# A change to a kernel

A Trainium2 kernel in raw Bass. Each change is traced through the code before it is run; then its result is given, and at the end why.

## The inputs

From the reference program:

~~~python
D_MODEL = 1024
BATCH = 1
SEQ = 256
DEPTH = 2
N_EVEN = (DEPTH + 1) // 2
N_ODD = DEPTH // 2
D_FF = 2816
N_MOD = 9
EPS = 1e-6
ATT_HEADS = 4
ATT_QK_DIM = 64
ATT_V_DIM = 2 * ATT_QK_DIM
QK_COLS = ATT_HEADS * 2 * ATT_QK_DIM
ATT_WIDTH = ATT_HEADS * ATT_V_DIM
Q_BLOCK = 128
POOL_WINDOWS = (2, 4, 8, 16)
POOL_GROUPS = len(POOL_WINDOWS)
POOL_WIDTH = D_MODEL // 2
POOL_GROUP_DIM = POOL_WIDTH // POOL_GROUPS
AB_IN_WIDTH = 2 * QK_COLS + ATT_WIDTH + POOL_WIDTH
MIX_WIDTH = ATT_WIDTH + POOL_WIDTH
CONV_WIDTH = D_MODEL
CONV_K = 3
DN_HEADS = 4
DN_HEAD_DIM = 128
DN_KEY_DIM = DN_HEADS * DN_HEAD_DIM
DN_VAL_DIM = DN_HEADS * DN_HEAD_DIM
DN_CONV = 4
DN_CHUNK = 64
CV_CHANNELS = 512
CV_KERNEL = 31
MLA_HEADS = 4
MLA_Q_LORA = 384
MLA_KV_LORA = 256
MLA_NOPE = 128
MLA_ROPE = 64
MLA_V = 128
ATTN_BLOCK = 128
ROPE_THETA = 10000.0
N_BRANCHES = 3
DEEPNORM_ALPHA = (2 * DEPTH) ** 0.25
DEEPNORM_BETA = (8 * DEPTH) ** -0.25
NORM_EPS = 1e-5
D_IN = sum(IN_SIZES)
def setup_inputs(seed=0):
    out = dict(first_inputs(seed))
    for name, value in second_inputs(seed + 1).items():
        if name != "x":
            out[name + "_2"] = value
    return out
def setup_inputs(seed=0):
    import zlib
    import numpy as np
    out = dict(_drawn_inputs(seed))
    spreads = {}
    factors = {'qk_norm_g': 3.956,
     'lambda_q1': 8.0,
     'lambda_q2': 2.885,
     'subln_g': 2.708,
     'b_gate_2': 8.0,
     'dn_a_log_2': 4.011,
     'dn_dt_bias_2': 3.927,
     'dn_norm_w_2': 8.0,
     'cv_glu_b_2': 8.0,
     'cv_dw_b_2': 8.0,
     'cv_ln_g_2': 8.0,
     'cv_ln_b_2': 8.0,
     'cv_b_pw2_2': 8.0,
     'mla_q_norm_w_2': 8.0,
     'mla_w_uq_2': 2.761,
     'mla_kv_norm_w_2': 8.0}
    for name, (base, spread) in spreads.items():
        noise = np.random.default_rng([zlib.crc32(name.encode()), seed]).standard_normal(out[name].shape)
        drawn = base * np.exp(spread * noise) if base else spread * noise
        out[name] = jnp.asarray(drawn.astype(out[name].dtype))
    for name, factor in factors.items():
        out[name] = (out[name] * factor).astype(out[name].dtype)
    return out
~~~

## The kernel

This version passes the check below. Parts that the changes do not touch are left out, as marked.

~~~python
import math
from contextlib import ExitStack
import concourse.bass as bass
from concourse import mybir
F32 = mybir.dt.float32
F32R = mybir.dt.float32r
BF16 = mybir.dt.bfloat16
I32 = mybir.dt.int32
ALU = mybir.AluOpType
ACT = mybir.ActivationFunctionType
AX = mybir.AxisListType.X
ds = bass.ds
P = 128
T = 256
TT = T // P
D = 1024
KT = D // P
DFF = 2816
PAIRS = DFF // 256
RING = 3
CH = 2048
HEADS = 4
QK_DIM = 64
A_EPS = 1e-6
# ... lines 25 to 41 left out
KR_AB = 72
# ... lines 43 to 47 left out
def block_kernel(nc, a, out):
    keep = ExitStack()
    with keep:
# ... lines 51 to 60 left out
        y_hi = sb("y_hi", [P, KT, T], F32R)
        y_lo = sb("y_lo", [P, KT, T], F32R)
        work = sb("work", [P, KT, T])
# ... lines 64 to 67 left out
        ident = sb("ident", [P, P])
# ... lines 69 to 73 left out
        ident_b = sb("ident_b", [P, P], BF16)
        cmask_b = sb("cmask_b", [P, P], BF16)
# ... lines 76 to 82 left out
        probs = sb("probs", [P, 2, 2, T])
        weights = sb("weights", [P, T])
        turned = sb("turned", [P, 2, P])
        sums = sb("sums", [P, 8, 2])
        negmax = sb("negmax", [P, 8, 2])
        recips = sb("recips", [P, 8, 2])
# ... lines 89 to 122 left out
        inv_count = carve(4, T)
        pool_w = carve(4, P)
# ... lines 125 to 127 left out
        a_cols = carve(85)
# ... lines 129 to 141 left out
        qk = carve(8, T)
        v_tok = carve(TT, 512)
# ... lines 144 to 184 left out
        par = flat(out_sb)
# ... lines 186 to 192 left out
        ps = keep.enter_context(nc.psum_tensor("ps", [P, 8, 512], F32))
# ... lines 194 to 238 left out
        y_hi_ready = sem("y_hi_ready")
        y_lo_ready = sem("y_lo_ready")
        at_scores = sem("at_scores")
        at_max = sem("at_max")
        at_probs = sem("at_probs")
        at_weights = sem("at_weights")
        at_turned = sem("at_turned")
        at_copied = sem("at_copied")
        at_out = sem("at_out")
        hd_sq = sem("hd_sq")
# ... lines 249 to 254 left out
        pooled = sem("pooled")
        pool_mm = sem("pool_mm")
# ... lines 257 to 339 left out
            return [j for j in range(width) if (m0 + j) % 3 == 2]
        def ordered_blocks(grp):
            return gate_blocks(grp) + col_blocks(grp)
        def gates_before(grp):
            return 2 * sum(len(gate_blocks(g)) for g in range(1, grp))
        def landing(grp, u):
            n = GROUPS[grp][2] + u
# ... lines 347 to 352 stand in the diff
            return 6 + 3 * l + j
        def at_half(c, t, half):
            return 4 * c + (2 * t + half + 1)
        def acc_count(c, t):
            return (0, 0, 2, 3, 5, 7, 8)[c] + (t + 1)
        def acc_count_b(l, j, t):
            return l * 5 + (10 + (0, 2, 3)[j] + t + 1)
# ... lines 360 to 374 left out
        def _(sp):
# ... lines 376 to 380 left out
            def load(src, kt, wait=True):
                s = slot_free(wait)
                n = src.shape[-1]
                dst = raw[s][:, 0:kt * n].rearrange("p (k n) -> p k n", k=kt)
                if kt > 1:
                    sp.dma_start(dst[:, kt // 2:kt, :], src[:, kt // 2:kt, :]).then_inc(landed[s], 16)
                    sp.dma_start(dst[:, 0:kt // 2, :], src[:, 0:kt // 2, :]).then_inc(landed[s], 16)
                else:
                    sp.dma_start(dst[:, :, 0:n // 2], src[:, :, 0:n // 2]).then_inc(landed[s], 16)
                    sp.dma_start(dst[:, :, n // 2:n], src[:, :, n // 2:n]).then_inc(landed[s], 16)
                at.n += 1
            def load_gu(wg, wu, start, half, wait=True):
                s = slot_free(wait)
                dst = raw[s][:].rearrange("p (k n) -> p k n", k=4)
                ks = slice(4 * half, 4 * half + 4)
                sp.dma_start(dst[:, :, 0:256], cols_of(wg, start)[:, ks, :]).then_inc(landed[s], 16)
                sp.dma_start(dst[:, :, 256:512], cols_of(wu, start)[:, ks, :]).then_inc(landed[s], 16)
# ... lines 398 to 411 left out
            def ffn_rest(wg, wu, wd, c, gains=None):
# ... lines 413 to 427 left out
                src = rows_of(wd, PAIRS - 1)
                dst = raw_d.rearrange("p (k n) -> p k n", k=2)
                sp.dma_start(dst[:, 0:1, :], src[:, 0:1, :]).then_inc(d_landed, 16)
                sp.dma_start(dst[:, 1:2, :], src[:, 1:2, :]).then_inc(d_landed, 16)
# ... lines 432 to 434 left out
            def ln_gains(l, j):
                for i, part in enumerate("gb"):
                    sp.dma_start(gain_shift[:, i, :], bc(a[f"ln{j + 1}_{part}_2"][ds(l, 1), :], (P, D)))\
# ... lines 438 to 447 left out
            def mix_a1():
                w = a["w_in_c"][0]
                for part in (1, 2, 0):
                    load(cols_of(w, part * D), KT)
                base = at.turns
                with sp.Fori(0, 3) as j:
                    at.turns = base + j
                    for part in (1, 2, 0):
                        load(cols_of(w, j * 256 + (part * D + 256)), KT)
# ... lines 457 to 461 left out
            def load_kr_ab(w):
                s = slot_free(True)
                dst = raw[s][:, 0:KT * KR_AB].rearrange("p (k n) -> p k n", k=KT)
                sp.dma_start(dst[:, :, 0:64], cols_of(w, C_KR, 64)).then_inc(landed[s], 16)
                sp.dma_start(dst[:, :, 64:KR_AB], cols_of(w, C_AB, 8)).then_inc(landed[s], 16)
# ... lines 467 to 475 left out
            for lo_, hi_, src in rows:
                sp.dma_start(a_rows[lo_:hi_, :], src).then_inc(params_in, 16)
# ... lines 478 to 525 left out
        def _(pool):
# ... lines 527 to 581 left out
            pool.dma_start(pool_w[:, :, :], a["pool_w"].rearrange("o g c d -> c (o g) d")).then_inc(params2_in, 16)
# ... lines 583 to 600 left out
            def windows():
                pool.wait_ge(evac, 8)
                for n, width in enumerate(WINDOWS):
                    half = width // 2
                    src = u_in if n == 0 else win[(n + 1) % 2]
                    dst = win[n % 2]
# ... lines 607 to 612 left out
                last.then_inc(pooled, 1)
# ... lines 614 to 708 left out
        def _(pe):
            at = Place()
            def take(j=0):
                pe.wait_ge(lo_ready, at.count(-j) + 1)
                return (at.n + j) % RING
            def used(last):
                last.then_inc(chunk_used, 1)
                at.n += 1
# ... lines 717 to 720 left out
            def cols_chunk(bank, vh, vl, kt=KT, n=256, waits=None, order=None, first=0):
# ... lines 722 to 725 left out
                for m in range(n // P):
                    dst = ps[:, bank + m // 2, T * (m % 2):T * (m % 2) + T]
# ... lines 728 to 765 left out
            def turn_hid(tiles):
                for t in tiles:
                    for k in range(2):
                        at_ = (2 * t + k) * P
                        last = pe.transpose(ps[:, 2, at_:at_ + P], hid[:, at_:at_ + P], ident[:])
# ... lines 771 to 786 left out
            def ffn(f, c, src, src_next, grp=None, params=None):
# ... lines 788 to 792 left out
                def pair(i, first=False, with_gates=False):
                    s = take()
# ... lines 795 to 797 left out
                    used(gate_up(s, 0, 1))
# ... lines 799 to 801 left out
                    s = take()
                    gate_up(s, 1, 0).then_inc(gu_ready, 1)
                    used(gate_up(s, 1, 1))
                    if with_gates:
                        gates(1)
                    s = take()
                    pe.wait_ge(hid_lo_ready, f * 12 + i)
                    down(*rows_in(s), 0, first)
                    used(down(*rows_in(s), 1, first))
                    if with_gates:
                        gates(2)
                s0 = take()
                x_ready(c, 0, 0)
                gate_up(s0, 0, 0)
                turn_x(c, 1, src)
                s1 = take(1)
# ... lines 818 to 820 left out
                used(gate_up(s0, 0, 1))
                x_ready(c, 1, 1)
                used(gate_up(s1, 1, 1))
# ... lines 824 to 835 left out
                sa = take()
# ... lines 837 to 840 left out
                sb_ = take(1)
# ... lines 842 to 845 left out
                sd = take(2)
# ... lines 847 to 850 left out
                used(gate_up(sa, 0, 1))
# ... lines 852 to 857 left out
                used(gate_up(sb_, 1, 1))
                used(down(*rows_in(sd), 1))
# ... lines 860 to 867 left out
            def mixer_start(c, src):
                repeat_last(20)
                turn_x(c, 1, src)
                repeat_last(22)
                x_ready(c, 1, 1)
            def out_rows(s, ks, t, first=False, final=False):
                xs = slice(t * P, t * P + P)
                return to_model(*rows_in(s, len(ks)), [y_hi[:, k, xs] for k in ks], [y_lo[:, k, xs] for k in ks],
                                t, first, final)
            def head_sums(tiles, src, bank, ready, value):
                pe.wait_ge(ready, value)
                for i in range(tiles):
                    for t in range(TT):
                        c = i * TT + t
                        last = pe.matmul(ps[:, bank, c:c + 1], src[:, i, t * P:t * P + P], ones[:, 0:1],
                                         start=True, stop=True)
                last.then_inc(hd_stats, 1)
            def head_rows(call, n, bank):
                pe.wait_ge(hd_diag, call + 1)
                for i in range(0, n, 4):
# ... lines 888 to 907 stand in the diff
                    pe.wait_ge(at_copied, item0 + (it + 1))
                    dst = ps[:, h // 2, T * (h % 2) + P * b:T * (h % 2) + P * b + P]
                    for kt in range(b + 1):
# ... lines 911 to 923 stand in the diff
            pe.transpose(ps[:, 0, 0:85], a_rows[:], ident[0:85, 0:85])
            pe.transpose(ps[:, 0, 128:200], b_rows[:, 0, :], ident[0:72, 0:72])
            pe.transpose(ps[:, 0, 256:328], b_rows[:, 1, :], ident[0:72, 0:72]).then_inc(rows_turned, 1)
            def first_sums(m, src, rhs, first=False):
                for t in range(KT):
                    last = pe.matmul(ps[:, 2, KT * m + t:KT * m + t + 1], src[:, t * P:t * P + P], rhs,
                                     start=(first and t == 0), stop=True, skip_group_check=True)
# ... lines 931 to 943 left out
            def mix_a0():
                for j in range(8):
                    bank = j % 3
                    if j >= 3:
                        pe.wait_ge(evac, j - 2)
                    if j in (4, 5):
                        s = take()
# ... lines 951 to 954 left out
                        for t in range(TT):
                            for i in range(4):
                                k = 4 * (j - 4) + i
                                xs = slice(t * P, t * P + P)
                                last = split_mm(ps[:, 1 + t, :], x_hi[:, k, xs], x_lo[:, k, xs], h[:, i, :],
                                                lw[:, i, :], k == 0, k == KT - 1)
                        used(last)
                    else:
                        cols_chunk(bank, x_hi, x_lo)
                    if j == 5:
                        pe.wait_ge(evac, 4)
                        for i in range(8):
                            for t in range(TT):
                                c = (i * TT + t) * 2
                                last = pe.matmul(ps[:, 4, c:c + 2], work[:, i, t * P:t * P + P], half_sel[:],
                                                 start=True, stop=True)
                        last.then_inc(hd_stats, 1)
                pe.wait_ge(hd_diag, 1)
                for i in range(16):
                    last = pe.matmul(ps[:, 4 + i // 4, (i % 4) * P:(i % 4) * P + P], bc_half[:, i, :], ident[:],
                                     start=True, stop=True)
# ... lines 976 to 1004 stand in the diff
                out_rows(s3, (2, 3), 0, final=True).then_inc(acc_ready, 1)
                used(out_rows(s1, (6, 7), 1))
                used(out_rows(s2, (0, 1), 1))
                turn_x(2, 0, xn)
                used(out_rows(s3, (2, 3), 1, final=True))
            def mix_a1():
                def turn(j, first):
                    if not first:
                        pe.wait_ge(c_copied, j)
                    cols_chunk(0, x_hi, x_lo)
                    if not first:
                        pe.wait_ge(cx_read, j)
                    cols_chunk(1, x_hi, x_lo)
                    if not first:
# ... lines 1019 to 1028 left out
                s0 = take()
                pe.wait_ge(y_lo_ready, 5)
                out_rows(s0, (0, 1), 0, first=True)
                used(out_rows(s0, (0, 1), 1, first=True))
                slots = [take(j) for j in range(2)]
                for j in range(2):
                    pe.wait_ge(y_lo_ready, 6 + j)
                    out_rows(slots[j], (2 * j + 2, 2 * j + 3), 0)
                slots.append(take(2))
                pe.wait_ge(y_lo_ready, 8)
                out_rows(slots[2], (6, 7), 0, final=True).then_inc(acc_ready, 1)
                for j in range(2):
                    used(out_rows(slots[j], (2 * j + 2, 2 * j + 3), 1))
                turn_x(5, 0, xn)
                used(out_rows(slots[2], (6, 7), 1, final=True))
# ... lines 1044 to 1053 left out
            def mix_b(l):
# ... lines 1055 to 1061 left out
                s = take()
# ... lines 1063 to 1067 left out
                used(last)
                proj(3)
                pe.wait_ge(kr_out, l + 1)
                for t in range(TT):
                    last = pe.transpose(ps[:, 3, T + KR_AB * t:T + KR_AB * t + KR_AB], kr_ab[:, t * P:t * P + P],
                                        ident[0:KR_AB, 0:KR_AB])
# ... lines 1074 to 1077 left out
                head_sums(8, work, 3, qkv_act, l * 6 + 4)
                for g in range(7, 9):
                    proj(g)
                head_rows(call_h(l, 0), 16, 4)
# ... lines 1082 to 1088 left out
                for i in range(8):
                    last = pe.matmul(ps[:, 6 + i // 4, (i % 4) * P:(i % 4) * P + P], diag[:, 8 + i, :], ident[:],
# ... lines 1091 to 1095 left out
                for c in range(2):
                    for h in range(HEADS):
                        kc = qkv[:, 4 + h, c * P:c * P + P]
                        pe.matmul(ps[:, 4 + c, h * P:h * P + P], kc, kc, start=True, stop=True)
                for c in range(2):
                    for h in range(HEADS):
# ... lines 1102 to 1108 left out
                for c in range(2):
                    for h in range(HEADS):
                        pe.transpose(ps[:, 4 + c, h * P:h * P + P], qkv[:, 4 + h, c * P:c * P + P], ident[:])
                for c in range(2):
                    for h in range(HEADS):
                        last = pe.transpose(ps[:, 6 + c, h * P:h * P + P], qkv[:, 8 + h, c * P:c * P + P], ident[:])
# ... lines 1115 to 1117 left out
                def half(h):
                    return [(i, slice((i % 4) * P, (i % 4) * P + P)) for i in range(4 * h, 4 * h + 4)]
                pe.wait_ge(e_first, l + 1)
                pe.wait_ge(evac, evac0 + 15)
                for h in range(2):
                    pe.matmul(ps[:, 2 + h, :], ident[:], emat[:, 4 * h:4 * h + 4, :], start=True, stop=True,
                              skip_group_check=True)
                pe.wait_ge(tok_done, l + 1)
                for h in range(2):
                    for i, cs in half(h):
                        last = pe.matmul(ps[:, 6 + h, cs], emat[:, i, :], ident[:], start=(i % 4 == 0), stop=True,
                                         skip_group_check=True)
                    last.then_inc(d_mm, 1)
                for s in range(1, LEVELS):
# ... lines 1132 to 1141 left out
                    if s + 1 < LEVELS:
                        for h in range(2):
                            parts_ready(h)
                            for i, cs in half(h):
                                last = pe.matmul(ps[:, 6 + h, cs], emat[:, i, :], tmat[:, i, :], start=False, stop=True,
                                                 skip_group_check=True)
                            last.then_inc(d_mm, 1)
                    for h in range(2):
                        if s + 1 == LEVELS:
                            parts_ready(h)
                        for i, cs in half(h):
                            last = pe.matmul(ps[:, 2 + h, cs], tmat[:, i, :], emat[:, i, :], start=False, stop=True,
                                             skip_group_check=True)
# ... lines 1155 to 1160 left out
                for h in range(HEADS):
# ... lines 1162 to 1166 left out
                for h in range(HEADS):
# ... lines 1168 to 1171 left out
                for h in range(HEADS):
# ... lines 1173 to 1175 left out
                for h in range(HEADS):
                    dst = ps[:, 6 + h // 2, T * (h % 2):T * (h % 2) + T]
                    pe.matmul(dst[:, 0:P], u_sb[:, h, :], qk_dec[:, h, :], start=True, stop=True)
                    pe.matmul(dst[:, P:T], s_state[:, h, :], q_dec[:, h, :], start=True, stop=False)
                    last = pe.matmul(dst[:, P:T], u_sb[:, 4 + h, :], qk_dec[:, 4 + h, :], start=False, stop=True)
                last.then_inc(o_mm, 1)
                proj(18)
                head_sums(4, work, 3, hd_sq, sq_at(l, 0))
                proj(19)
                head_rows(call_h(l, 1), 8, 4)
                proj(20)
                def branch(j, first):
                    for c in range(2):
                        cols_chunk(4 + 2 * c, y_hi, y_lo, kt=4, n=512, first=first,
# ... lines 1190 to 1194 left out
                pe.wait_ge(hd_sq, sq_at(l, 1))
                for i in range(4):
                    for t in range(TT):
                        pe.matmul(ps[:, 3, t:t + 1], work[:, 4 + i, t * P:t * P + P], ones[:, 0:1],
                                  start=(i == 0 and t == 0), stop=(i == 3), skip_group_check=True)
                        last = pe.matmul(ps[:, 3, 2 + t:3 + t], conv[:, i, t * P:t * P + P], ones[:, 0:1],
                                         start=False, stop=(i == 3), skip_group_check=True)
                last.then_inc(hd_stats, 1)
                proj(23)
                head_rows(call_h(l, 2), 4, 3)
# ... lines 1205 to 1207 left out
                pe.wait_ge(hd_sq, sq_at(l, 2))
                for i in range(5):
                    for t in range(TT):
                        c = t if i < 3 else 2 + t
                        last = pe.matmul(ps[:, 3, c:c + 1], work[:, i, t * P:t * P + P], ones[:, 0:1],
                                         start=(i == 0 and t == 0), stop=(i in (2, 4)), skip_group_check=True)
                last.then_inc(hd_stats, 1)
                proj(25)
                head_rows(call_h(l, 3), 4, 3)
# ... lines 1217 to 1220 left out
                for h in range(HEADS):
# ... lines 1222 to 1224 left out
                for h in range(HEADS):
# ... lines 1226 to 1234 left out
                for h in range(HEADS):
                    for k in range(2):
                        pe.matmul(ps[:, 6 + h // 2, T * (h % 2):T * (h % 2) + T], ukv[:, k, 256 * h:256 * h + P],
                                  low[:, 3 + k, :], start=(k == 0), stop=(k == 1))
                ukv_v = ukv[:].rearrange("p k (h n) -> p k h n", h=HEADS)
                pe.wait_ge(rope_done, l + 1)
                for t in range(TT):
                    for k in range(2):
                        last = pe.matmul(ps[:, 4 + t, :], low[:, 3 + k, t * P:t * P + P], ukv_v[:, k, :, P:2 * P],
                                         start=(k == 0), stop=(k == 1))
                last.then_inc(mla_mm, 1)
# ... lines 1246 to 1253 stand in the diff
                              skip_group_check=True)
                attention(l * 8 + 8, 1, score, v_mla)
                branch(2, 4)
                def y_pair(i):
                    pe.wait_ge(y_lo_ready, call_y(l, 6) + (i + 1))
                slots = [take(j) for j in range(2)]
                y_pair(0)
                for j in range(2):
                    out_rows(slots[j], (j,), 0, first=j == 0)
                slots.append(take(2))
                y_pair(1)
                out_rows(slots[2], (2, 3), 0)
                y_pair(2)
                for j in range(2):
                    used(out_rows(slots[j], (j,), 1, first=j == 0))
                slots.append(take(1))
                out_rows(slots[3], (4, 5), 0)
                slots.append(take(2))
                y_pair(3)
                out_rows(slots[4], (6, 7), 0, final=True).then_inc(acc_ready, 1)
                for j in (2, 3):
                    used(out_rows(slots[j], (2 * j - 2, 2 * j - 1), 1))
                turn_x(border_b(l, 1), 0, xt)
                used(out_rows(slots[4], (6, 7), 1, final=True))
            with pe.Fori(0, 2) as l:
                at.turns = l * LAYER_TURNS
                at.n = B0
                def turn_params():
                    pe.wait_ge(lay_rows, l * (11 * 16) + 11 * 16)
                    pe.transpose(ps[:, 3, 256:380], rows3[:], ident[0:124, 0:124])
                    pe.transpose(ps[:, 3, 0:58], rows1[:], ident[0:58, 0:58])
                    pe.transpose(ps[:, 3, 128:176], rows2[:], ident[0:48, 0:48]).then_inc(lay_turned, 1)
# ... lines 1286 to 1291 left out
        def _(act):
# ... lines 1293 to 1295 left out
            def convert():
# ... lines 1297 to 1300 left out
                f(w_hi[s][:, 0:n], raw[s][:, 0:n], ACT.Copy).then_inc(hi_ready, 1)
                at.n += 1
            def ahead(n):
                while at.n < min(n, limit[0]):
                    convert()
# ... lines 1306 to 1311 left out
            def normed(c, t):
                act.wait_ge(rstd_ready, 2 * c + t + 1)
                for half in range(2):
                    cols = slice(512 * half, 512 * half + 512)
                    f(xn[:, t, cols], xt[:, t, cols], ACT.Copy, scale=n_rstd[:, t:t + 1]).then_inc(h_ready, 1)
            def turned_x(t, half):
                return ps[:, 4 + 2 * t + half, :].rearrange("p (k n) -> p k n", k=4)
            def modulated(c, t):
                act.wait_ge(mod_ready, mod_group(c) + 1)
                for half in range(2):
                    act.wait_ge(xt_done, at_half(c, t, half))
                    for i in range(4):
                        k = 4 * half + i
                        last = f(x_fm[:, t, k, :], turned_x(t, half)[:, i, :], ACT.Identity,
                                 bias=mod[:, 3 * c, k:k + 1], scale=norm_col[:, c, k:k + 1])
                    last.then_inc(w_ready, 1)
            def rounded_x(c, t):
                for half in range(2):
                    act.wait_ge(xt_done, at_half(c, t, half))
                    f(x_hi[:, 4 * half:4 * half + 4, t * P:t * P + P], turned_x(t, half), ACT.Copy).then_inc(x_hi_ready, 1)
            def ffn(f_no, b, back, front=None, back_next=None):
# ... lines 1333 to 1338 left out
                def hid_rounded(count, tiles):
                    act.wait_ge(hid_turned, f_no * 12 + count)
                    t0, n = tiles[0], len(tiles)
                    f(hid_hi[:, t0:t0 + n, :, :], ps[:, 2, 2 * P * t0:2 * P * (t0 + n)]
                      .rearrange("p (t k n) -> p t k n", t=n, k=2), ACT.Copy).then_inc(hid_hi_ready, 1)
# ... lines 1344 to 1362 left out
                f(d_hi, raw_d, ACT.Copy).then_inc(d_hi_ready, 1)
# ... lines 1364 to 1379 left out
                    front[0](1)
                    front[1](1)
            act.wait_ge(cols_ready, 1)
            f(c_act[:], a_cols[:, 77:85], ACT.Silu).then_inc(c_ready, 1)
            def exps(it, item0, heads, scale):
                act.wait_ge(at_max, item0 + (it + 1))
                if it >= 2:
# ... lines 1387 to 1406 stand in the diff
            def y_round(count0, made, src, pair):
                act.wait_ge(y_made, made)
                f(y_hi[:, 2 * pair:2 * pair + 2, :], src[:, 2 * pair:2 * pair + 2, :], ACT.Copy)\
                    .then_inc(y_hi_ready, 1)
            def mix_a0(b):
                for j in range(8):
                    ahead(b + j + 3)
                    chunk_done(b + j)
                    src = ps[:, j % 3, :].rearrange("p (k n) -> p k n", k=2)
                    if j < 4:
                        f(qk[:, 2 * j:2 * j + 2, :], src, ACT.Copy)
                        f(work[:, 2 * j:2 * j + 2, :], src, ACT.Square).then_inc(evac, 1)
                    elif j == 5:
                        f(v_tok[:, 0, :], ps[:, 1, :], ACT.Copy).then_inc(evac, 1)
                        f(v_tok[:, 1, :], ps[:, 2, :], ACT.Copy).then_inc(evac, 1)
# ... lines 1422 to 1438 stand in the diff
                for j in range(4):
                    n = b + 3 * j
                    chunk_done(n)
                    if j:
                        act.wait_ge(cx_read, j)
                    f(c_sb[:], ps[:, 0, :].rearrange("p (k n) -> p k n", k=2), ACT.Copy).then_inc(c_copied, 1)
                    ahead(n + 6)
                    y_round(4, 2 + j + 1, work, j)
                    if j == 2:
                        act.wait_ge(rope_conv, 1)
                        f(sin_t[:], angle, ACT.Sin)
                        f(cos_t[:], angle, ACT.Sin, scale=0.5).then_inc(rope_sin, 1)
# ... lines 1451 to 1476 left out
            f(lam[:, 1:3], ps[:, 2, 400:402], ACT.Exp).then_inc(lam_exp, 1)
# ... lines 1478 to 1488 left out
            def mix_b(l):
                n0 = B_MIX
                def bank(g):
# ... lines 1492 to 1495 left out
                def act_qkv(g):
# ... lines 1497 to 1499 left out
                    if g < 4:
                        act.drain()
                        last = f(work[:, 2 * g:2 * g + 2, :], pair, ACT.Square)
                    last.then_inc(qkv_act, 1)
                def gate_out(g):
# ... lines 1505 to 1508 left out
                    for i in range(2):
                        m = 2 * j + i
                        last = f(gate[:, m, :], bank(g)[:, T * i:T * i + T], ACT.Sigmoid,
                                 bias=cols1[:, CB_GATE + 8 * br + m:CB_GATE + 8 * br + m + 1])
                    last.then_inc(evac, 1)
                for g in range(6):
# ... lines 1515 to 1517 left out
                    f(stage[:], bank(g), ACT.Copy)
                    for i in range(2):
                        t = 2 * g + i
                        last = f(qkv[:, t, :], bank(g)[:, T * i:T * i + T], ACT.Copy, scale=cols2[:, 36 + t:37 + t])
                    last.then_inc(evac, 1)
                    act_qkv(g)
                    if g == 2:
                        ahead(n0 + 6)
                        chunk_done(n0 + 3)
                        f(k_rope[:], ps[0:64, 3, 0:T], ACT.Copy)
                        f(kr_ab, ps[0:KR_AB, 3, 0:T], ACT.Copy).then_inc(kr_out, 1)
                    if g == 3:
                        act.wait_ge(ab_mm, l + 1)
                        f(ab[:], ps[:, 3, T:T + TT * KR_AB].rearrange("p (t n) -> p t n", t=TT)[:, :, 64:KR_AB], ACT.Copy)\
                            .then_inc(ab_copied, 1)
                    if g == 4:
                        act.wait_ge(ab_in, l + 1)
                        f(gl[:, 2, :], gl[:, 1, :], ACT.Exp)
                        f(gl[:, 3, :].rearrange("p (t h) -> p t h", t=TT), ab[:, :, 4:8], ACT.Exp, scale=-1.0)
                        f(gl[:, 4, 0:4], head_par[:, 0, :], ACT.Exp).then_inc(ab_exp, 1)
                for g in (6, 7):
                    arrived(g)
                    f(z_act[:, 2 * (g - 6):2 * (g - 6) + 2, :], bank(g).rearrange("p (k n) -> p k n", k=2), ACT.Silu)\
                        .then_inc(evac, 1)
                for g in range(8, 12):
# ... lines 1543 to 1547 left out
                    for i in range(2):
                        t = 2 * p + i
                        c = CB_GLU + 4 * gated + t
                        last = f(sig[:, i, :] if gated else glu[:, t, :], bank(g)[:, T * i:T * i + T],
# ... lines 1552 to 1554 left out
                f(emat[:], emat[:], ACT.Exp)
                f(gl[:, 8, 0:4], gcol[:, 4:8], ACT.Exp)
                f(gl[:, 8, 4:8], gl[:, 11, 0:4], ACT.Exp)
                f(q_dec[:], ps[:, 5, :].rearrange("p (h n) -> p h n", h=HEADS), ACT.Exp)
                f(tmat[:], ps[:, 6:8, :].rearrange("p b (h n) -> p (b h) n", n=P), ACT.Copy, scale=-1.0)\
                    .then_inc(dec_exp, 1)
                def low_out(g):
                    arrived(g)
                    f(low[:, g - 12, :], bank(g)[:, 0:T], ACT.Copy).then_inc(evac, 1)
# ... lines 1564 to 1578 left out
                f(wt[:], ps[:, 6, :].rearrange("p (h n) -> p h n", n=P), ACT.Copy).then_inc(u_copied, 1)
# ... lines 1580 to 1582 left out
                f(work[:, 0:4, :], two_banks(6), ACT.Square).then_inc(hd_sq, 1)
# ... lines 1584 to 1592 left out
                f(work[:, 4:8, :], conv[:], ACT.Square).then_inc(hd_sq, 1)
                gate_out(22)
                ahead(n0 + 29)
                for i in range(2):
# ... lines 1597 to 1601 left out
                    f(y_hi[:, 4 + 2 * i:6 + 2 * i, :], work[:, 4 + 2 * i:6 + 2 * i, :], ACT.Copy).then_inc(y_hi_ready, 1)
# ... lines 1603 to 1605 left out
                f(work[:, 0:5, :], low[:], ACT.Square).then_inc(hd_sq, 1)
# ... lines 1607 to 1610 left out
                f(q_rope[:], ps[0:64, 6:8, :].rearrange("p b (k n) -> p (b k) n", k=2), ACT.Copy).then_inc(mla_sb, 1)
# ... lines 1612 to 1614 left out
                f(v_mla[:], ps[:, 4:6, :], ACT.Copy).then_inc(mla_sb, 1)
                gate_out(28)
                attention(l * 8 + 8, 1, 192 ** -0.5)
                for i in range(2):
                    src = ps[:, i, :].rearrange("p (k n) -> p k n", k=2)
                    f(work[:, 4 + 2 * i:6 + 2 * i, :], src, ACT.Copy)
                    f(y_hi[:, 4 + 2 * i:6 + 2 * i, :], src, ACT.Copy).then_inc(y_hi_ready, 1)
# ... lines 1622 to 1644 left out
        def _(dve):
# ... lines 1646 to 1654 left out
            def ahead(n):
                while at.n < min(n, limit[0]):
                    convert()
# ... lines 1658 to 1738 left out
            def ada_summed(grp, i):
                last = v.tensor_reduce(ada_red[:, i, :], turn_row(grp).rearrange("p (c n) -> p c n", n=32), AX, ALU.add)
# ... lines 1741 to 1757 left out
            def gate_rest(grp, n):
                j = gate_blocks(grp)[n // 2]
                g = (GROUPS[grp][0] + j) // 3
                cols = slice(512 * (n % 2), 512 * (n % 2) + 512)
# ... lines 1762 to 1765 left out
            def mod_finish(grp):
# ... lines 1767 to 1770 left out
                for i in range(0, len(blocks), 2):
                    m, two = m0 + blocks[i], min(2, len(blocks) - i)
                    for q in range(4):
                        qs = slice(32 * q, 32 * q + 32)
                        v.tensor_tensor(mod[qs, m:m + two, :], got[qs, i:i + two, :, q], bias[qs, m:m + two, :], ALU.add)
                dve.drain()
                for j in blocks:
                    n = (m0 + j) // 3
                    if (m0 + j) % 3 == 1:
                        v.scalar_tensor_tensor(out=norm_col[:, n, :], in0=mod[:, m0 + j, :], scalar=1.0,
                                               in1=a_cols[:, 8 * n:8 * n + 8], op0=ALU.add, op1=ALU.mult)
                dve.drain().then_inc(mod_ready, 1)
            def ffn(f_no, b, back, border, grp=None, params=None):
                def made(i, t):
                    dve.wait_ge(gate_read, f_no * (2 * PAIRS) + (i * 2 + (t + 1)))
                    ts = slice(t * T, t * T + T)
# ... lines 1787 to 1828 left out
                else:
# ... lines 1830 to 1833 left out
                    for i in range(1, n):
                        count = (total - late) * i // (n - 1) - (total - late) * (i - 1) // (n - 1)
                        pair(i, tuple((count + part) // 4 for part in (3, 1, 2, 0)), gates if i == n - 1 else 0)
# ... lines 1837 to 1847 left out
                made(n, 0)
                hid_rest(n + 1, (0,))
                if params:
                    params()
                if grp is not None and col_blocks(grp):
                    mod_finish(grp)
                border(lambda: made(n, 1), lambda: hid_rest(n + 2, (1,)), b + FFN_CH)
# ... lines 1855 to 1863 stand in the diff
                def weight(it):
                    n = P * (it // HEADS + 1)
                    par = it % 2
                    dve.wait_ge(at_probs, item0 + (it + 1))
                    v.reciprocal(recips[:, it, 0:heads], sums[:, it, 0:heads])
                    dve.drain()
                    if it >= 1:
                        dve.wait_ge(at_turned, item0 + it)
                    if heads == 1:
                        v.tensor_scalar(weights[:, 0:n], probs[:, par, 0, 0:n], recips[:, it, 0:1], None, ALU.mult)\
                            .then_inc(at_weights, 1)
                        return
                    v.tensor_scalar(weights[:, 0:n], probs[:, par, 1, 0:n], recips[:, it, 1:2], lam[:, 0:1],
                                    ALU.mult, ALU.mult)
# ... lines 1878 to 1888 stand in the diff
                lo_of(y_lo[:, sl, :], whole[:, sl, :], y_hi[:, sl, :]).then_inc(y_lo_ready, 1)
            def head_scales(call, bank, n, inv, eps, meanwhile=None):
                dve.wait_ge(hd_stats, call + 1)
                v.tensor_scalar(moment[:, 0:n], ps[:, bank, 0:n], inv, eps, ALU.mult, ALU.add).then_inc(hd_moment, 1)
                if meanwhile:
                    meanwhile()
                dve.wait_ge(hd_rstd, call + 1)
# ... lines 1896 to 1899 left out
            v.tensor_copy(a_cols[:], ps[:, 0, 0:85])
# ... lines 1901 to 1903 left out
            def late_constants():
                dve.wait_ge(const_ready, 2)
                v.tensor_copy(ident_b[:], ident[:])
                v.tensor_copy(cmask_b[:], cmask)
# ... lines 1908 to 1911 left out
                for n, width in enumerate(WINDOWS):
                    v.tensor_scalar(inv_count[:, n, :], win[1][:, 0, :], 1.0 / width, None, ALU.max)
# ... lines 1914 to 1933 left out
            v.scalar_tensor_tensor(out=norm_col[:, 0, :], in0=mod[:, 1, :], scalar=1.0, in1=a_cols[:, 0:8],
# ... lines 1935 to 1941 left out
            v.tensor_scalar(sub_gain[:], a_cols[:, 48:49], 1.0 - LAM_INIT, None, ALU.mult)
# ... lines 1943 to 1982 left out
            def mix_a0(b):
                for j in range(8):
                    ahead(b + j + 3)
                    if j == 5:
                        head_scales(0, 4, 32, 1.0 / QK_DIM, A_EPS)
# ... lines 1988 to 1991 left out
                dve.drain()
                v.tensor_scalar(lam[:, 0:1], lam[:, 3:4], -LAM_INIT, None, ALU.add)
                dve.wait_ge(hd_rows, 1)
                for i in range(4):
                    last = v.scalar_tensor_tensor(
                        out=qk[:, 2 * i:2 * i + 2, :], in0=qk[:, 2 * i:2 * i + 2, :], scalar=qk_gain[:, i // 2:i // 2 + 1],
                        in1=ps[:, 4 + i, :].rearrange("p (k n) -> p k n", k=2), op0=ALU.mult, op1=ALU.mult)
# ... lines 1999 to 2013 stand in the diff
            def rope_angles():
                dve.wait_ge(rope_pow, 1)
                dve.wait_ge(rope_in, 16)
                v.tensor_copy(angle, pos_i)
                dve.drain()
                v.tensor_scalar(angle, angle, inv_freq[:, 2:3], None, ALU.mult)
                dve.drain()
# ... lines 2021 to 2026 left out
                for part in (part1, part2, two_pi - part1 - part2):
                    dve.drain()
                    v.scalar_tensor_tensor(out=angle, in0=turns_f, scalar=-part, in1=angle, op0=ALU.mult, op1=ALU.add)
# ... lines 2030 to 2036 left out
            def mix_a1(b):
                for j in range(4):
# ... lines 2039 to 2045 left out
                    for tap in range(3):
                        for i in range(2):
                            t = 2 * j + i
                            col = a_cols[:, 53 + 8 * tap + t:54 + 8 * tap + t]
                            if tap == 0:
                                v.tensor_scalar(work[:, t, :], vpad[:, i, 0:T], col, None, ALU.mult)
                            else:
                                v.scalar_tensor_tensor(out=work[:, t, :], in0=vpad[:, i, tap:T + tap], scalar=col,
                                                       in1=work[:, t, :], op0=ALU.mult, op1=ALU.add)
# ... lines 2055 to 2058 left out
                    v.tensor_tensor(work[:, 2 * j:2 * j + 2, :], work[:, 2 * j:2 * j + 2, :],
# ... lines 2060 to 2062 left out
                    y_rest(4 + j + 1, work, j)
# ... lines 2064 to 2079 left out
            def mix_b(l):
# ... lines 2081 to 2199 left out
                v.tensor_tensor(emat[:], bmat[:], bc(ident[:].unsqueeze(1), (P, 8, P)), ALU.add).then_inc(e_first, 1)
# ... lines 2201 to 2204 left out
                for c in range(2):
                    col = gl[:, 8, 4:8] if c == 0 else gl[:, 7, 0:4]
# ... lines 2207 to 2242 left out
                for i in range(2):
# ... lines 2244 to 2248 left out
                    v.tensor_tensor(work[:, sl, :], work[:, sl, :], z_act[:, sl, :], ALU.mult).then_inc(y_made, 1)
# ... lines 2250 to 2388 left out
~~~

## The check

Each version is built for the chip and then run in the instruction-level simulator with its race detector on. The run must end, and the outputs must be finite and agree with the reference within bounds. A version can fail by a data race, a semaphore race, a deadlock, NaN or inf, wrong values, a read of memory that it has not written, or a refusal by the build. The simulator fills memory that was never written with NaN and refuses most reads of bytes that still belong to an earlier tile. The race detector takes semaphore waits and drains, with what follows from them, as order. Queue order serves between TensorE's matmuls and transposes, except in the row-tile case below; on another engine it does not order a compute instruction's write after an earlier compute instruction's read, whatever the distance. It also counts as data races, when nothing orders them, two engines on one PSUM bank and 32-partition quadrant, reads included; two matmuls from different row tiles of one tiling mode into one bank and quadrant; and two Pool instructions in which different Q7 cores both read or both write the same 16 partitions, the cores being counted from each operand's start partition. A wait on an engine's compute instruction covers its earlier compute instructions. Most reads of SBUF or PSUM bytes last written under another tensor's name are refused, padding included.

## Change 1, to the kernel above

~~~diff
--- before.py
+++ after.py
@@ -347,6 +347,11 @@
             return n % LANDINGS, n // LANDINGS + 1
         def turn_row(grp):
             return gate_row[:, (2, 2, 1, 2)[grp], :]
+        def score_at(it, heads):
+            bank = 4 + 2 * (it % 2) if heads == 2 else 4 + it % 3
+            return ps[:, bank:bank + heads, 0:T]
+        def pooled_at(i):
+            return ps[:, 3, T * (i % 2):T * (i % 2) + T]
         def border_b(l, j):
             return 7 + 3 * l + j
         def call_n(l, j):
@@ -888,20 +893,21 @@
                     w = min(4, n - i)
                     last = pe.matmul(ps[:, bank + i // 4, 0:w * P], ones[:], diag[:, i:i + w, :], start=True, stop=True)
                 last.then_inc(hd_rows, 1)
-            def attention(item0, heads, score, v_tiles):
+            def attention(item0, heads, score, v_tiles, between=None):
+                ahead_of = 2 if heads == 2 else 3
                 def scores(it):
-                    if it >= 2:
-                        pe.wait_ge(at_probs, item0 + (it - 1))
+                    if it >= ahead_of:
+                        pe.wait_ge(at_probs, item0 + (it - ahead_of + 1))
                     b = it // HEADS
-                    score(it % HEADS, b, 4 + 2 * (it % 2))
                     for j in range(heads):
-                        last = pe.matmul(ps[:, 4 + 2 * (it % 2) + j, P * b:P * b + P], ident_b[:], cmask_b[:],
+                        score(it % HEADS, j, b, score_at(it, heads)[:, j, 0:P * (b + 1)])
+                        last = pe.matmul(score_at(it, heads)[:, j, P * b:P * b + P], ident_b[:], cmask_b[:],
                                          start=False, stop=True, skip_group_check=True)
                     last.then_inc(at_scores, 1)
                 def turn(it):
                     pe.wait_ge(at_weights, item0 + (it + 1))
                     for kt in range(it // HEADS + 1):
-                        last = pe.transpose(ps[:, 2 + it % 2, kt * P:kt * P + P], weights[:, kt * P:kt * P + P], ident[:])
+                        last = pe.transpose(ps[:, 2, kt * P:kt * P + P], weights[:, kt * P:kt * P + P], ident[:])
                     last.then_inc(at_turned, 1)
                 def values(it):
                     h, b = it % HEADS, it // HEADS
@@ -911,13 +917,15 @@
                         last = pe.matmul(dst, v_tiles[:, kt, h * P:h * P + P], turned[:, kt, :],
                                          start=(kt == 0), stop=(kt == b))
                     last.then_inc(at_out, 1)
-                scores(0)
-                scores(1)
+                for it in range(ahead_of):
+                    scores(it)
                 for it in range(8):
                     turn(it)
-                    if it + 2 < 8:
-                        scores(it + 2)
+                    if it + ahead_of < 8:
+                        scores(it + ahead_of)
                     values(it)
+                    if between:
+                        between(it)
             pe.wait_ge(const_ready, 1)
             pe.wait_ge(const_dve, 1)
             pe.wait_ge(params_in, 6 * 16)
@@ -976,29 +984,31 @@
                 last.then_inc(hd_rows, 1)
                 pe.wait_ge(hd_scaled, 1)
                 pe.wait_ge(evac, 8)
-                def score(h, b, bank):
-                    for j in range(2):
-                        part = slice(64 * j, 64 * j + 64)
-                        pe.matmul(ps[:, bank + j, 0:P * (b + 1)], qk[part, h, P * b:P * b + P],
-                                         qk[part, 4 + h, 0:P * (b + 1)], start=True, stop=False,
-                                         skip_group_check=True)
-                attention(0, 2, score, v_tok)
-                pe.wait_ge(pooled, 1)
-                for i in range(4):
-                    last = pe.matmul(ps[:, 2 + i // 2, T * (i % 2):T * (i % 2) + T], pool_w[:, i, :], inv_count[:, i, :],
-                                     start=True, stop=True)
-                last.then_inc(pool_mm, 1)
-                head_sums(4, work, 4, hd_sq, 1)
-                head_rows(1, 8, 6)
+                def score(h, j, b, dst):
+                    part = slice(64 * j, 64 * j + 64)
+                    pe.matmul(dst, qk[part, h, P * b:P * b + P], qk[part, 4 + h, 0:P * (b + 1)], start=True, stop=False,
+                              skip_group_check=True)
+                def between(it):
+                    if it in (5, 7):
+                        if it == 5:
+                            pe.wait_ge(pooled, 1)
+                        else:
+                            pe.wait_ge(y_hi_ready, 1)
+                        for i in range(it - 5, it - 3):
+                            last = pe.matmul(pooled_at(i), pool_w[:, i, :], inv_count[:, i, :], start=True, stop=True)
+                        last.then_inc(pool_mm, 1)
+                attention(0, 2, score, v_tok, between)
                 s0 = take()
                 pe.wait_ge(y_lo_ready, 1)
                 out_rows(s0, (4, 5), 0, first=True)
+                head_sums(4, work, 0, hd_sq, 1)
                 s1 = take(1)
                 pe.wait_ge(y_lo_ready, 2)
                 out_rows(s1, (6, 7), 0)
+                used(out_rows(s0, (4, 5), 1, first=True))
+                head_rows(1, 8, 0)
+                s2 = take(1)
                 pe.wait_ge(y_lo_ready, 3)
-                used(out_rows(s0, (4, 5), 1, first=True))
-                s2 = take(1)
                 out_rows(s2, (0, 1), 0)
                 s3 = take(2)
                 pe.wait_ge(y_lo_ready, 4)
@@ -1246,8 +1256,7 @@
                 proj(28)
                 pe.wait_ge(mla_sb, l * 2 + 2)
                 pe.wait_ge(evac, evac0 + 29)
-                def score(h, b, bank):
-                    dst = ps[:, bank, 0:P * (b + 1)]
+                def score(h, j, b, dst):
                     pe.matmul(dst, q_nope[:, h, P * b:P * b + P], k_nope[:, h, 0:P * (b + 1)], start=True, stop=False,
                               skip_group_check=True)
                     pe.matmul(dst, q_rope[:, h, P * b:P * b + P], k_rope[:, 0:P * (b + 1)], start=False, stop=False,
@@ -1387,20 +1396,22 @@
                     act.wait_ge(at_weights, item0 + (it - 1))
                 n = P * (it // HEADS + 1)
                 for j in range(heads):
-                    last = f(probs[:, it % 2, j, 0:n], ps[:, 4 + 2 * (it % 2) + j, 0:n], ACT.Exp,
+                    last = f(probs[:, it % 2, j, 0:n], score_at(it, heads)[:, j, 0:n], ACT.Exp,
                              bias=negmax[:, it, j:j + 1], scale=scale, accum_out=sums[:, it, j:j + 1])
                 last.then_inc(at_probs, 1)
-            def attention(item0, heads, scale):
+            def attention(item0, heads, scale, between=None):
                 exps(0, item0, heads, scale)
+                exps(1, item0, heads, scale)
                 for it in range(8):
-                    if it < 7:
-                        exps(it + 1, item0, heads, scale)
                     act.wait_ge(at_turned, item0 + (it + 1))
                     if it >= 1:
                         act.wait_ge(at_out, item0 + it)
                     n = it // HEADS + 1
-                    f(turned[:, 0:n, :], ps[:, 2 + it % 2, 0:n * P].rearrange("p (k n) -> p k n", k=n),
-                      ACT.Copy).then_inc(at_copied, 1)
+                    f(turned[:, 0:n, :], ps[:, 2, 0:n * P].rearrange("p (k n) -> p k n", k=n), ACT.Copy).then_inc(at_copied, 1)
+                    if it + 2 < 8:
+                        exps(it + 2, item0, heads, scale)
+                    if between:
+                        between(it)
                 act.wait_ge(at_out, item0 + 8)
             def two_banks(b):
                 return ps[:, b:b + 2, :].rearrange("p b (k n) -> p (b k) n", k=2)
@@ -1422,17 +1433,22 @@
                     elif j > 5:
                         f(u_in[:, 2 * (j - 6):2 * (j - 6) + 2, :], src, ACT.Copy).then_inc(evac, 1)
                 ahead(b + 11)
-                attention(0, 2, QK_DIM ** -0.5)
+                def pool_out(i):
+                    act.wait_ge(pool_mm, i // 2 + 1)
+                    src = pooled_at(i)
+                    col = a_cols[:, 49 + i:50 + i]
+                    f(work[:, 4 + i, :], src, ACT.Copy, scale=col)
+                    return f(y_hi[:, 4 + i, :], src, ACT.Copy, scale=col)
+                def between(it):
+                    if it == 6:
+                        pool_out(0)
+                        pool_out(1).then_inc(y_hi_ready, 1)
+                attention(0, 2, QK_DIM ** -0.5, between)
                 f(out_sb[:], two_banks(0), ACT.Copy)
                 f(work[:, 0:4, :], two_banks(0), ACT.Square).then_inc(hd_sq, 1)
-                act.wait_ge(pool_mm, 1)
-                for i in range(4):
-                    src = ps[:, 2 + i // 2, T * (i % 2):T * (i % 2) + T]
-                    col = a_cols[:, 49 + i:50 + i]
-                    f(work[:, 4 + i, :], src, ACT.Copy, scale=col)
-                    last = f(y_hi[:, 4 + i, :], src, ACT.Copy, scale=col)
-                    if i % 2:
-                        last.then_inc(y_hi_ready, 1)
+                pool_out(2)
+                pool_out(3).then_inc(y_hi_ready, 1)
+                ahead(b + 12)
                 for i in range(2):
                     y_round(0, i + 1, work, i)
             def mix_a1(b):
@@ -1855,9 +1871,8 @@
             def attention(item0, heads, scale):
                 def largest(it):
                     n = P * (it // HEADS + 1)
-                    par = it % 2
                     dve.wait_ge(at_scores, item0 + (it + 1))
-                    v.tensor_reduce(recips[:, it, 0:heads], ps[:, 4 + 2 * par:4 + 2 * par + heads, 0:n], AX, ALU.max)
+                    v.tensor_reduce(recips[:, it, 0:heads], score_at(it, heads)[:, :, 0:n], AX, ALU.max)
                     dve.drain()
                     v.tensor_scalar(negmax[:, it, 0:heads], recips[:, it, 0:heads], -scale, None, ALU.mult)\
                         .then_inc(at_max, 1)
@@ -1878,11 +1893,13 @@
                     dve.drain()
                     v.scalar_tensor_tensor(out=weights[:, 0:n], in0=probs[:, par, 0, 0:n], scalar=recips[:, it, 0:1],
                                            in1=weights[:, 0:n], op0=ALU.mult, op1=ALU.add).then_inc(at_weights, 1)
-                largest(0)
+                ahead_of = 2 if heads == 2 else 3
+                for it in range(ahead_of):
+                    largest(it)
                 for it in range(8):
-                    if it < 7:
-                        largest(it + 1)
                     weight(it)
+                    if 0 < it <= 8 - ahead_of:
+                        largest(it + ahead_of - 1)
             def y_rest(count, whole, pair):
                 dve.wait_ge(y_hi_ready, count)
                 sl = slice(2 * pair, 2 * pair + 2)
@@ -1999,15 +2016,15 @@
                 last.then_inc(hd_scaled, 1)
                 ahead(b + 11)
                 attention(0, 2, QK_DIM ** -0.5)
-                head_scales(1, 4, 8, 1.0 / P, A_EPS)
+                y_rest(1, work, 2)
+                head_scales(1, 0, 8, 1.0 / P, A_EPS, lambda: y_rest(2, work, 3))
                 make_diag(8, hd_diag)
-                for i in range(2):
-                    y_rest(i + 1, work, 2 + i)
+                ahead(b + 12)
                 dve.wait_ge(hd_rows, 2)
                 for i in range(2):
                     v.scalar_tensor_tensor(
                         out=work[:, 2 * i:2 * i + 2, :], in0=out_sb[:, 2 * i:2 * i + 2, :], scalar=sub_gain[:, 0:1],
-                        in1=ps[:, 6 + i, :].rearrange("p (k n) -> p k n", k=2), op0=ALU.mult, op1=ALU.mult)\
+                        in1=ps[:, i, :].rearrange("p (k n) -> p k n", k=2), op0=ALU.mult, op1=ALU.mult)\
                         .then_inc(y_made, 1)
                 for i in range(2):
                     y_rest(i + 3, work, i)
~~~

### Trace

1. The diff, hunk by hunk.
- New helpers: `score_at` (banks 4-5 / 6-7 for two heads, 4, 5, 6 in turn for one) and `pooled_at` (bank 3).
- PE `attention`: `ahead_of` 2 or 3, mask after each score, turns always in bank 2, a `between` hook.
- PE `mix_a0`: pooling matmuls in `between(5)` and `between(7)`, two `pool_mm` increments; `head_sums` in bank 0, `head_rows` in banks 0-1, both among the `out_rows`.
- PE `mix_b`: new `score` signature.
- ACT: `exps(0)` and `exps(1)` first, then copy before `exps(it + 2)`; `pool_out` at it=6 and after attention; `ahead(b + 12)`.
- DVE: `largest` run ahead, `y_rest(1)` and `y_rest(2)` earlier, stats from bank 0, rows from banks 0-1, `ahead(b + 12)`.

2. Score banks, two heads. it=0 uses 4-5, it=1 uses 6-7, and it=2 returns to 4-5 after `at_probs` 1. `exps(0)` had waited for `at_max` 1, so both the DVE and ACT reads are over. The last, it=7, waits for `at_probs` 6, which covers it=5 in banks 6-7.
Each bank gets a score with start=True and then its mask with start=False. The j=0 and j=1 row tiles write different banks, so the reordered calls put no two 64-row tiles into one bank.

3. Score banks, one head. Banks run 4,5,6,4,5,6,4,5. `scores(3)` waits for `item0 + 1`, so bank 4 is free; `scores(7)` waits for `item0 + 5`, freeing bank 5 from it=4. Does the newly used bank 5 still hold the V projection? `f(v_mla[:], ps[:, 4:6, :]...)` carries the second `mla_sb` increment of the layer, and PE waits for `l * 2 + 2`. Bank 6 was already written by the old `scores(1)` under the same waits. Closed.

4. Can the new interleaving lock up with two heads? PE: scores 0, 1; turn 0 needs `at_weights` 1. DVE: largest 0, 1; weight 0 needs `at_probs` 1, from ACT's prologue. ACT copies turn 0, then `exps(2)` needs `at_max` 3. DVE reaches `largest(2)` after `weight(1)`, which needs `at_probs` 2 (prologue) and `at_turned` 1. `largest(2)` needs `at_scores` 3, which PE gives after turn 0 and `at_probs` 1. At it=6 DVE runs `largest(7)`; the condition 0 < it <= 6 gives 2 through 7. No cycle.

5. The same with one head. DVE runs largest 0,1,2, then 3..7 at it=1..5. `weight(2)` needs `at_probs` 3, from ACT `exps(2)` after copy 0; that needs only `at_max` 3 and `at_weights` 1. `exps(3)` follows copy 1, which needs `at_turned` 2 and `at_out` 1; PE supplies both once `at_copied` 1 and `at_weights` 2 are there. PE's `scores(7)` comes at it=4 and DVE's `largest(7)` at it=5. It runs through.

6. One turn bank: does turn(it+1) overwrite bank 2 under ACT? `values(it)` waits for `at_copied` at `it + 1` and stands before turn(it+1). `turned` is rewritten after `at_out`, `weights` after `at_turned`. `probs[:, it % 2]` is rewritten after `at_weights` at `it - 1`, which is `weight(it - 2)`. `recips[:, it]` is rewritten by `reciprocal` after `negmax` read it; the `at_probs` wait reaches back through `at_max` to that read, so the write after read has an order.

7. Pooling in bank 3. After values(5), PE waits for `pooled` 1 and writes pieces 0 and 1. The Pool side waits for `evac` 8, reached when `v_tok` adds two to the six others, before attention starts. The printed part of `windows` waits on nothing from attention; any wait in its left-out lines is unseen. ACT at it=6 waits for `pool_mm` 1, reads bank 3 and increments `y_hi_ready` on piece 1, which covers the piece 0 reads as earlier ACT work. PE at it=7 waits for that 1 before rewriting the same columns. After attention, `pool_out(2)` and `pool_out(3)` wait for 2//2+1 = 2 and 3//2+1 = 2. Each matmul is its own start/stop group, so clearing written-bits harms nothing finished.
Early writes to `work[:, 4:6]`: the last printed reader is PE's half_sel sum, ordered through `hd_stats`, `hd_diag` and attention. Whether a left-out line waits on `pool_mm` 1 to reuse `pool_w` cannot be told.

8. Statistics in bank 0. ACT copies and squares banks 0-1 and then increments `hd_sq`; `head_sums` waits for it before writing columns 0..7. `head_rows(1, 8, 0)` waits for `hd_diag` 2, after DVE read those columns. It fills banks 0 and 1, four blocks each, and DVE reads `ps[:, i, :]` after `hd_rows` 2. PE's later users of those banks stand after the wait for `y_lo_ready` 3, issued by DVE after both reads.

9. `out_rows` banks are left out. The old order ran t=1 only after `y_lo_ready` 3, which matches banks 6-7; `turn_x(2, 0, xn)` going into 4-5 after `acc_ready` matches t=0 there. Now t=1 starts after `y_lo_ready` 2. Is a reader of 6-7 left? The rows moved to 0-1, and turn 7 had waited for `at_weights` 8, hence every `exps` and `largest`. Free.

10. Post-attention cycle check. PE: `y_lo_ready` 1 comes from DVE `y_rest(1, work, 2)`, needing `y_hi_ready` 1, present. Then `head_sums` gives `hd_stats` 2, and DVE's `head_scales` writes `moment` and runs `y_rest(2)`, needing ACT's `pool_out(3)`, which precedes ACT's `ahead(b + 12)`. PE passes `y_lo_ready` 2 and frees s0 = chunk b+8. Chunk b+11 shares its slot of three, so ACT and DVE can convert it. PE's `head_rows` needs `hd_diag`, issued before DVE's `ahead`. `take(1)` for s2 is chunk b+10, already covered by `ahead(b + 11)`. s3 is b+11. ACT's `y_round` follows conversion and waits for `y_made` from DVE, which follows `hd_rows`. No ring closes.

11. Counts: `y_hi_ready` rises pair 2, pair 3, pair 0, pair 1, and the `y_rest` values 1,2,3,4 match; the chunks go (4,5),(6,7),(0,1),(2,3). The hook is optional, so the `mix_b` calls still fit. Matmul and activation operands keep their kinds.

12. No printed line yields a fault. The riskiest access is the rewriting of bank 3 while ACT evacuates it, closed by `pe.wait_ge(y_hi_ready, 1)`; next is chunk b+11's conversion, closed by the early release of s0. What remains is unseen reuse keyed on `pool_mm`. The forecast is a pass.

Verdict before the run: it passes the check (chance of passing: 85 in 100).

### Result

The version passed the check. It also gave the right result on a Trainium2 chip.

## Why change 1 passed

A near version failed with a data race:

~~~text
PsumBankConflict: PSUM bank conflict (core 0): DVE READ(ps) and the earlier PE WRITE(ps) both use PSUM bank 4, partitions 0-31, and nothing orders them: the earlier instruction is PE instruction #1373 and engine DVE is only synchronized with PE instructions through #1371.
Prior Instruction I-3017 :  PE Matmult out=[dt.float32@ps_set+2304:[[4096, 128], [1, 128]]] in=[dt.bfloat16@cmask_b_set:[[128, 128], [1, 128]], dt.bfloat16@ident_b_set:[[128, 128], [1, 128]]] start_tensor_calc=False stop_tensor_calc=True tile_size=(128, 128) tile_position=(0, 0) 
[cut]
~~~

From that version to this one (the hunks that bear on the fault; 5 others are left out):

~~~diff
--- before.py
+++ after.py
@@ -348,11 +348,9 @@
         def turn_row(grp):
             return gate_row[:, (2, 2, 1, 2)[grp], :]
-        def score_at(it):
-            n = it % 3
-            return ps[:, 4:8, :].rearrange("p (j b) n -> p j b n", j=2)[:, :, n // 2, T * (n % 2):T * (n % 2) + T]
+        def score_at(it, heads):
+            bank = 4 + 2 * (it % 2) if heads == 2 else 4 + it % 3
+            return ps[:, bank:bank + heads, 0:T]
         def pooled_at(i):
-            return ps[:, 3, T * i:T * i + T] if i < 2 else ps[:, 1 + 2 * i, T:2 * T]
-        def turned_at(it):
-            return ps[:, 2, T * (it % 2):T * (it % 2) + T].rearrange("p (k n) -> p k n", n=P)
+            return ps[:, 3, T * (i % 2):T * (i % 2) + T]
         def border_b(l, j):
             return 7 + 3 * l + j
@@ -897,11 +895,12 @@
                 last.then_inc(hd_rows, 1)
             def attention(item0, heads, score, v_tiles, between=None):
+                ahead_of = 2 if heads == 2 else 3
                 def scores(it):
-                    if it >= 3:
-                        pe.wait_ge(at_probs, item0 + (it - 2))
+                    if it >= ahead_of:
+                        pe.wait_ge(at_probs, item0 + (it - ahead_of + 1))
                     b = it // HEADS
                     for j in range(heads):
-                        score(it % HEADS, j, b, score_at(it)[:, j, 0:P * (b + 1)])
-                        last = pe.matmul(score_at(it)[:, j, P * b:P * b + P], ident_b[:], cmask_b[:],
+                        score(it % HEADS, j, b, score_at(it, heads)[:, j, 0:P * (b + 1)])
+                        last = pe.matmul(score_at(it, heads)[:, j, P * b:P * b + P], ident_b[:], cmask_b[:],
                                          start=False, stop=True, skip_group_check=True)
                     last.then_inc(at_scores, 1)
@@ -919,10 +918,10 @@
                                          start=(kt == 0), stop=(kt == b))
                     last.then_inc(at_out, 1)
-                for it in range(3):
+                for it in range(ahead_of):
                     scores(it)
                 for it in range(8):
                     turn(it)
-                    if it + 3 < 8:
-                        scores(it + 3)
+                    if it + ahead_of < 8:
+                        scores(it + ahead_of)
                     values(it)
                     if between:
@@ -1871,5 +1873,5 @@
                     n = P * (it // HEADS + 1)
                     dve.wait_ge(at_scores, item0 + (it + 1))
-                    v.tensor_reduce(recips[:, it, 0:heads], score_at(it)[:, 0:heads, 0:n], AX, ALU.max)
+                    v.tensor_reduce(recips[:, it, 0:heads], score_at(it, heads)[:, :, 0:n], AX, ALU.max)
                     dve.drain()
                     v.tensor_scalar(negmax[:, it, 0:heads], recips[:, it, 0:heads], -scale, None, ALU.mult)\
@@ -1892,10 +1894,11 @@
                     v.scalar_tensor_tensor(out=weights[:, 0:n], in0=probs[:, par, 0, 0:n], scalar=recips[:, it, 0:1],
                                            in1=weights[:, 0:n], op0=ALU.mult, op1=ALU.add).then_inc(at_weights, 1)
-                for it in range(3):
+                ahead_of = 2 if heads == 2 else 3
+                for it in range(ahead_of):
                     largest(it)
                 for it in range(8):
                     weight(it)
-                    if it + 3 < 8:
-                        largest(it + 3)
+                    if 0 < it <= 8 - ahead_of:
+                        largest(it + ahead_of - 1)
             def y_rest(count, whole, pair):
                 dve.wait_ge(y_hi_ready, count)
~~~

The place most easily broken is a score write while DVE still takes the maximum of an earlier item. PE issues `scores(1)` without waiting for `largest(0)`, so only the bank choice keeps them apart. With two heads, `bank = 4 + 2 * (it % 2) if heads == 2 else 4 + it % 3` puts item 0 in banks 4-5 and item 1 in 6-7. `scores(2)` returns to 4-5 only after `at_probs` 1, and that follows `largest(0)` through `at_max`. With one head, three items take banks 4, 5 and 6.

The near version ran three items ahead and packed them by column halves. Item 0 took banks 4 and 6, columns 0:256, and item 1 the same banks, columns 256:512. The message's PE write is the mask matmul at `ps_set+2304`, which is 4*512 + 256: bank 4, item 1, first head. It is #1373, two past #1371, matching one score and one mask per head. The DVE read is then likely `largest(0)`, since DVE is synchronized only through #1371.

The deciding rule comes from the check and the Trainium skill's PSUM page: two engines may not use one bank and quadrant unordered, even at disjoint columns. The skill page measures this as a hardware error on trn2. The near version was not run on a chip; the passing one was.

The trace in hindsight. The forecast was right. Steps 2 and 3 decided it: the bank lists and the `at_probs` values 1 and 6 with two heads, 1 and 5 with one, recount correctly. Step 2 tests reuse of a bank but never sets `scores(1)` beside `largest(0)` in words; its 4-5 against 6-7 covers that pair. Step 12 names bank 3 as riskiest, while the near run failed in bank 4. Step 9 inferred the `out_rows` banks from left-out lines, and step 7 left Pool's waits and any reuse keyed on `pool_mm` open. The pass settles those doubts for the check, and the chip run gave the right result.

To carry over. When a change lets PE run further ahead into PSUM, list the bank of every item in flight and compare it with what DVE and ACT may still be reading. Separate columns of one bank do not separate the engines.
